# A change to a kernel

A Trainium2 kernel in Tile. Each change is traced through the code before it is run; then its result is given, and at the end why.

## The inputs

From the reference program:

~~~python
D_MODEL = 1024
BATCH = 1
SEQ = 1024
DEPTH = 1
DEC_BATCH = 1
DEC_SEQ = 32
PAST_LEN = 256
CHUNK = 64
HEAD_DIM = 64
H_MLSTM = 4
H_FOX = 8
G_GMLP = 4
D_MLSTM = H_MLSTM * HEAD_DIM
D_FOX = H_FOX * HEAD_DIM
D_GMLP = G_GMLP * HEAD_DIM
D_MIX = D_MLSTM + D_FOX + D_GMLP
MLP_CHUNK = 128
Q_BLOCK = 128
D_FF = ((8 * D_MODEL + 3 * 256 - 1) // (3 * 256)) * 256
IN_SIZES = (D_MLSTM, D_MLSTM, D_MLSTM, D_MLSTM, H_MLSTM, H_MLSTM, D_FOX, D_FOX, D_FOX, H_FOX, D_GMLP, D_GMLP)
N_IN = 4 * D_MLSTM + 2 * H_MLSTM + 3 * D_FOX + H_FOX + 2 * D_GMLP
ALPHA = (2 * DEPTH) ** 0.25
BETA = (8 * DEPTH) ** -0.25
LN_EPS = 1e-5
HN_EPS = 1e-6
FOX_SCALE = HEAD_DIM ** -0.5
kernel_name = "hybrid_mlstm_fox_gmlp_stream_step"
_drawn_inputs = setup_inputs
def setup_inputs(seed: int = 0) -> dict:
    key = jax.random.key(seed)
    ks = jax.random.split(key, 40)
    cnt = [0]
    def nk():
        cnt[0] += 1
        return ks[cnt[0] - 1]
    def nrm(shape, s=1.0):
        return s * jax.random.normal(nk(), shape, jnp.float32)
    def uni(shape, lo, hi):
        return jax.random.uniform(nk(), shape, jnp.float32, lo, hi)
    return {
        'x_prompt': nrm((BATCH, SEQ, D_MODEL)),
        'x_sample': nrm((DEC_BATCH, DEC_SEQ, D_MODEL)),
        'cache_fox_k': nrm((DEPTH, DEC_BATCH, PAST_LEN, H_FOX, HEAD_DIM)),
        'cache_fox_v': nrm((DEPTH, DEC_BATCH, PAST_LEN, H_FOX, HEAD_DIM)),
        'cache_fox_logf': jax.nn.log_sigmoid(3.5 + nrm((DEPTH, DEC_BATCH, PAST_LEN, H_FOX))),
        'state_mlstm_C': nrm((DEPTH, DEC_BATCH, H_MLSTM, HEAD_DIM, HEAD_DIM), 0.5),
        'state_mlstm_n': nrm((DEPTH, DEC_BATCH, H_MLSTM, HEAD_DIM), 0.5),
        'state_mlstm_m': nrm((DEPTH, DEC_BATCH, H_MLSTM)),
        'c_prompt': nrm((BATCH, D_MODEL)),
        'c_sample': nrm((DEC_BATCH, D_MODEL)),
        'w_ada': nrm((DEPTH, D_MODEL, 6 * D_MODEL), 0.5 * D_MODEL ** -0.5),
        'b_ada': nrm((DEPTH, 6 * D_MODEL), 0.05),
        'w_in': nrm((DEPTH, D_MODEL, N_IN), D_MODEL ** -0.5),
        'b_mlstm_i': nrm((DEPTH, H_MLSTM), 0.1),
        'b_mlstm_f': uni((DEPTH, H_MLSTM), 3.0, 6.0),
        'mlstm_norm_g': 1.0 + nrm((DEPTH, D_MLSTM), 0.05),
        'b_fox_f': uni((DEPTH, H_FOX), 2.0, 5.0),
        'gmlp_ln_g': 1.0 + nrm((DEPTH, D_GMLP), 0.05),
        'gmlp_ln_b': nrm((DEPTH, D_GMLP), 0.05),
        'gmlp_ws': nrm((DEPTH, G_GMLP, MLP_CHUNK, MLP_CHUNK), MLP_CHUNK ** -0.5),
        'gmlp_bs': 1.0 + nrm((DEPTH, G_GMLP, MLP_CHUNK), 0.1),
        'w_o': nrm((DEPTH, D_MIX, D_MODEL), BETA * D_MIX ** -0.5),
        'ln1_g': 1.0 + nrm((DEPTH, D_MODEL), 0.05),
        'ln1_b': nrm((DEPTH, D_MODEL), 0.05),
        'w_gate': nrm((DEPTH, D_MODEL, D_FF), D_MODEL ** -0.5),
        'w_up': nrm((DEPTH, D_MODEL, D_FF), D_MODEL ** -0.5),
        'w_down': nrm((DEPTH, D_FF, D_MODEL), BETA * D_FF ** -0.5),
        'ln2_g': 1.0 + nrm((DEPTH, D_MODEL), 0.05),
        'ln2_b': nrm((DEPTH, D_MODEL), 0.05),
    }
def setup_inputs(seed=0):
    import zlib
    import numpy as np
    out = dict(_drawn_inputs(seed))
    spreads = {}
    factors = {'cache_fox_logf': 31.829, 'mlstm_norm_g': 8.0, 'gmlp_bs': 3.118}
    for name, (base, spread) in spreads.items():
        noise = np.random.default_rng([zlib.crc32(name.encode()), seed]).standard_normal(out[name].shape)
        drawn = base * np.exp(spread * noise) if base else spread * noise
        out[name] = __import__('jax').numpy.asarray(drawn.astype(out[name].dtype))
    for name, factor in factors.items():
        out[name] = (out[name] * factor).astype(out[name].dtype)
    return out
~~~

## The kernel

This version passes the check below. Parts that the changes do not touch are left out, as marked.

~~~python
from contextlib import ExitStack
import concourse.bass as bass
import concourse.tile as tile
from concourse import mybir
from concourse.masks import make_causal_mask, make_identity, make_upper_triangular
F32 = mybir.dt.float32
F32R = mybir.dt.float32r
AF = mybir.ActivationFunctionType
ALU = mybir.AluOpType
AX = mybir.AxisListType
PSUM = bass.MemoryType.PSUM
DRAM = bass.MemoryType.DRAM
P = 128
D = 1024
KT = 8
S = 1024
T = 1056
NS = 32
PAST = 256
GO = (0, 512)
GN = (512, 544)
QD = 3
MM = (((0, 256), (256, 512)), ((0, 272), (272, 544)))
LN = MM
GROUPS = ((0, 3), (3, 3), (6, 4), (10, 4), (14, 4), (18, 4))
WOB = 5
RAW = 3
WB = 3
ALPHA = 2.0 ** 0.25
LN_EPS = 1e-5
HN_EPS = 1e-6
NEG = -1e30
def f(ap):
    return ap.bitcast(F32)
class Kernel:
    def __init__(self, ctx, tc, d):
        self.ctx, self.tc, self.nc, self.d = ctx, tc, tc.nc, d
        self.n = 0
        self.phase = "start"
    def pool(self, name, bufs=1, ctx=None, **kw):
        if "space" not in kw:
            kw["reuse_waits"] = "tile"
        return (ctx or self.ctx).enter_context(self.tc.tile_pool(name=name, bufs=bufs, **kw))
    def t(self, pool, shape, dt=F32, tag=None, bufs=None):
        self.n += 1
        kw = {} if bufs is None else {"bufs": bufs}
        return pool.tile(shape, dt, tag=tag, name=f"{self.phase}_{tag}_{self.n}", **kw)
    def load(self, out, in_):
        self.nc.sync.dma_start(out, in_)
    def store(self, out, in_):
        self.nc.sync.dma_start(out, in_)
    def weights(self, src, nk, ncol, eng=None):
        nc = self.nc
        out = []
        step = min(nk, 1056 // ncol)
        for k0 in range(0, nk, step):
            w = step * ncol
            raw = self.t(self.wp, [P, 1056], F32, "raw", RAW)
            self.load(raw[:, :w], src[:, k0 * ncol:k0 * ncol + w])
            hi = self.t(self.wp, [P, 1056], F32R, "whi", WB)
            lo = self.t(self.wp, [P, 1056], F32R, "wlo", WB)
            nc.scalar.copy(hi[:, :w], raw[:, :w])
            (eng or nc.vector).tensor_tensor(lo[:, :w], raw[:, :w], f(hi[:, :w]), ALU.subtract)
            for k in range(step):
                out.append((hi[:, k * ncol:(k + 1) * ncol], lo[:, k * ncol:(k + 1) * ncol]))
        return out
    def gemm(self, ps, w, cols, xh, xl, start=True, stop=True):
        nc = self.nc
        n = len(w)
        for k in range(n):
            hi, lo = w[k][0][:, cols], w[k][1][:, cols]
            nc.tensor.matmul(ps, hi, xh(k), start=start and k == 0, stop=False)
            nc.tensor.matmul(ps, hi, xl(k), start=False, stop=False)
            nc.tensor.matmul(ps, lo, xh(k), start=False, stop=stop and k == n - 1)
    def constants(self):
# ... lines 76 to 112 left out
        nc.scalar.activation(e, self.ct, AF.Exp, scale=-1.0)
# ... lines 114 to 119 left out
        self.sf = t([72, NS], "sf")
    def ada(self, u, pool, tag, bufs, ppool, ptag):
        self.phase = "ada"
        nc = self.nc
        ps = self.t(ppool, [P, 512], F32, ptag)
        for half in range(2):
            raw = self.t(pool, [P, 1056], F32, tag, bufs)[:, :1024]
            self.load(raw, self.d["w_ada"][u, :, half * 1024:(half + 1) * 1024])
            for k in range(4):
                nc.tensor.matmul(ps[32 * k:32 * k + 32, :256], self.c32[:, 4 * half + k, :],
                                 raw[:, k * 256:(k + 1) * 256], start=half == 0, stop=half == 1)
        a = self.t(self.pada, [P, 256], F32, "adas", 2)
        nc.scalar.copy(a, ps[:, :256])
        pt = ps[:, 256:512]
        for half in range(2):
            nc.tensor.transpose(pt[:, half * P:(half + 1) * P], a[:, half * P:(half + 1) * P], self.ident)
        m = self.t(self.pada, [P, 4], F32, "adam", 2)
        nc.vector.tensor_reduce(m.rearrange("p (h j) -> p h j", h=2), pt.rearrange(
            "p (h g j) -> p h j g", h=2, g=4)[:, :, 0:2, :], AX.X, ALU.add)
        self.ada_end(u, m)
    def ada_end(self, u, po):
        for half in range(2):
            self.nc.vector.tensor_scalar(self.mod[:, u, half, :], po[:, 2 * half:2 * half + 2],
                                         self.colp[:, 2 * u + half:2 * u + half + 1],
                                         1.0 if half == 1 or u >= 16 else 0.0, ALU.add, ALU.add)
        if u >= 16:
            self.nc.vector.tensor_scalar(self.mod[:, u], self.mod[:, u], 1.0 / ALPHA, None, ALU.mult)
    def ada_late(self, u):
        self.phase = "ada"
        nc = self.nc
        acc = self.t(self.pl, [P, 256], F32, "adac0", 2)
        acs = self.t(self.pl, [P, 512], F32, "adac1", 1)
        for half in range(2):
            raw = self.t(self.pl, [P, 1024], F32, "late", 2)
            self.load(raw, self.d["w_ada"][u, :, half * 1024:(half + 1) * 1024])
            for k in range(4):
                w, c = raw[:, k * 256:(k + 1) * 256], self.cs[:, 4 * half + k, 0:1]
                if half or k:
                    nc.vector.scalar_tensor_tensor(acc, w, c, acc, ALU.mult, ALU.add)
                else:
                    nc.vector.tensor_scalar(acc, w, c, None, ALU.mult)
            nc.gpsimd.tensor_tensor(raw.rearrange("p (k e) -> p k e", k=4), raw.rearrange("p (k e) -> p k e", k=4),
                                    self.cs[:, 4 * half:4 * half + 4, 1:2].to_broadcast([P, 4, 256]), ALU.mult)
            nc.gpsimd.tensor_tensor(acs if half == 0 else raw[:, :512], raw[:, :512], raw[:, 512:], ALU.add)
        nc.gpsimd.tensor_tensor(acs, acs, raw[:, :512], ALU.add)
        nc.gpsimd.tensor_tensor(acs[:, :256], acs[:, :256], acs[:, 256:], ALU.add)
        po = self.t(self.pt, [P, 512], F32, "t")
        for half in range(2):
            for i in range(2):
                nc.tensor.matmul(po[:, 2 * half + i:2 * half + i + 1],
                                 (acs if i else acc)[:, half * P:(half + 1) * P], self.one, start=True, stop=True)
        self.ada_end(u, po)
    def modcol(self, what, k):
        u, half = {"sh1": (k, 0), "sc1": (k, 1), "sh2": (8 + k, 0), "sc2": (8 + k, 1),
                   "g1": (16 + k // 2, k % 2), "g2": (20 + k // 2, k % 2)}[what]
        return [self.mod[:, u, half, j:j + 1] for j in range(2)]
    def parts(self, c, lo, hi):
        if c == 0 or hi <= 512:
            return ((lo, hi, 0),)
        return ((lo, 512, 0), (512, hi, 1)) if lo < 512 else ((lo, hi, 1),)
    def h1(self, k):
        nc = self.nc
# ... lines 182 to 187 left out
        for g in range(2):
            hi, lo = self.h1t[g]
            src = h[:, GO[g]:GO[g] + GN[g]]
            nc.scalar.copy(hi[:, k, :], src)
            nc.vector.tensor_tensor(lo[:, k, :], src, f(hi[:, k, :]), ALU.subtract)
        nc.scalar.copy(self.hs[:, k, 0:NS], h[:, S:])
        nc.vector.tensor_tensor(self.hs[:, k, NS:], h[:, S:], f(self.h1t[1][0][:, k, 512:]), ALU.subtract)
    def h1parts(self, o, n):
        g = o // 512
        o -= GO[g]
        return [lambda k, x=x: x[:, k, o:o + n] for x in self.h1t[g]]
    def ranges(self, groups):
        return [(GO[g] + a, b - a) for g in groups for a, b in MM[g]]
    def fm_unit(self, src, evac, groups=(0, 1)):
        self.phase = "fm"
        w = self.weights(src, KT, P)
        for o, n in self.ranges(groups):
            ps = self.t(self.pg, [P, 512], F32, "g")
            self.gemm(ps[:, :n], w, slice(0, P), *self.h1parts(o, n))
            evac(o, n, ps[:, :n])
    def fm_first(self, src, evac):
        self.phase = "fm"
        parts = [(m, o, n) for o, n in ((0, 512), (512, 272), (784, 272)) for m in range(2)]
        banks = [self.t(p, [P, 512], F32, x) for p, x in
                 ((self.pg, "g"), (self.pg, "g"), (self.pg, "g"), (self.pss, "s"), (self.pss, "s"), (self.po, "o"))]
        w = None
        self.ada(0, self.p0, "araw", 7, self.pt, "t")
        for k in range(KT):
            if k < KT - 1:
                self.ada(k + 1, self.p0, "araw", 7, self.pt, "t")
            self.h1(k)
            self.phase = "fm"
            if w is None:
                w = self.weights(src, KT, 256)
            for (m, o, n), ps in zip(parts, banks):
                h, l = self.h1parts(o, n)
                self.gemm(ps[:, :n], w[k:k + 1], slice(m * P, (m + 1) * P), lambda _: h(k), lambda _: l(k),
                          start=k == 0, stop=k == KT - 1)
        for (m, o, n), ps in zip(parts, banks):
            for x in range(0, n, 272):
                y = min(n, x + 272)
                evac[m](o + x, y - x, ps[:, x:y])
    def tm_unit(self, src, ncol, evac, tiles=range(9)):
        nc = self.nc
        self.phase = "tm"
        w = self.weights(src, KT, ncol)
        for tt in tiles:
            ps = self.t(self.pg, [P, 512], F32, "g")
            for k in range(KT):
                hi, lo = w[k]
                if tt < 8:
                    xh, xl = (x(k) for x in self.h1parts(tt * P, P))
                    nc.tensor.matmul(ps[:, :ncol], xh, hi, start=k == 0, stop=False)
                    nc.tensor.matmul(ps[:, :ncol], xh, lo, start=False, stop=False)
                    nc.tensor.matmul(ps[:, :ncol], xl, hi, start=False, stop=k == 7)
                else:
                    if k:
                        nc.tensor.matmul(ps[:32, :ncol], self.hs[:, k, 0:NS], lo, start=False, stop=False)
                    nc.tensor.matmul(ps[:64, :ncol], self.hs[:, k, :], hi, start=k == 0, stop=k == 7)
                    if k == 0:
                        nc.tensor.matmul(ps[:32, :ncol], self.hs[:, k, 0:NS], lo, start=False, stop=False)
            if tt < 8:
                evac(tt, ps, P)
            else:
                tmp = self.t(self.sm, [NS, 264], F32, "tmsum", 1)
                nc.scalar.copy(tmp[:, :ncol], ps[32:64, :ncol])
                r = self.t(self.sm, [NS, 264], F32, "tmres", 1)
                nc.vector.tensor_tensor(r[:, :ncol], ps[:32, :ncol], tmp[:, :ncol], ALU.add)
                evac(tt, r, NS) if evac != self.evac_gmlp else evac(tt, r, NS, ps)
    def evac_v(self, half):
        nc = self.nc
        def evac(tt, ps, n):
            nc.vector.tensor_copy(self.G[:n, tt, 8 * half:8 * half + 8], ps[:n, 256:264])
            cols = slice(256 * half, 256 * half + 256)
            if tt == 8:
                nc.vector.tensor_copy(self.vs[:, cols], ps[:n, :256])
                self.store(self.d["o_vs"][:, cols], self.vs[:, cols])
                return
            raw = self.t(self.sm, [P, 256], F32, "traw", 2)
            nc.scalar.copy(raw, ps[:, :256])
            self.store(self.d["o_v"][tt * P:(tt + 1) * P, cols], raw)
            hl = self.t(self.sm, [P, 4, 2, 64], F32R, "vhl", 2)
            src = ps[:, :256].rearrange("p (h e) -> p h e", h=4)
            nc.vector.tensor_copy(hl[:, :, 0, :], src)
            nc.vector.tensor_tensor(hl[:, :, 1, :], src, f(hl[:, :, 0, :]), ALU.subtract)
            self.store(self.dv[:, tt, 512 * half:512 * half + 512],
                       f(hl).rearrange("p h two e -> p (h two e)"))
        return evac
    def evac_raw(self, dst):
        nc = self.nc
        def evac(tt, ps, n):
            if tt < 8:
                raw = self.t(self.sm, [P, 256], F32, "traw", 2)
                nc.scalar.copy(raw, ps[:, :256])
                self.store(dst[:, tt, :], raw)
            else:
                self.store(dst[:n, tt, :], ps[:n, :256])
        return evac
    def rstd(self, out, var, eps, sp, tag, bufs=1):
        nc = self.nc
        nc.scalar.activation(out, var, AF.Ln, bias=eps)
        nc.scalar.activation(out, out, AF.Exp, scale=-0.5)
        v = self.t(sp, list(out.shape), F32, tag, bufs)
        nc.vector.scalar_tensor_tensor(v, var, eps, out, ALU.add, ALU.mult)
        nc.vector.tensor_tensor(v, v, out, ALU.mult)
        nc.vector.tensor_scalar(v, v, -0.5, 1.5, ALU.mult, ALU.add)
        nc.vector.tensor_tensor(out, out, v, ALU.mult)
    def evac_gv(self, tt, ps, n):
        nc = self.nc
        st = self.t(self.sm, [P, 6], F32, "bst", 2)
# ... lines 298 to 307 left out
        if tt == 8:
            self.store(self.d["o_vn"], v[:n])
    def evac_qk(self, h):
        nc = self.nc
        def evac(o, n, ps):
            hi = self.t(self.sm, [P, 272], F32R, "qkh", 3)
            lo = self.t(self.sm, [P, 272], F32R, "qkl", 2)
            kr = self.t(self.sm, [P, 272], F32, "qkr", 3)
            nc.scalar.activation(hi[:, :n], ps, AF.Copy, scale=self.qsc)
            nc.vector.scalar_tensor_tensor(lo[:, :n], ps, self.qsc, f(hi[:, :n]), ALU.mult, ALU.subtract)
            nc.gpsimd.tensor_tensor(kr[:, :n], f(hi[:, :n]), f(lo[:, :n]), ALU.add)
            self.store(self.dqh[h, :, o:o + n], f(hi[:, :n]))
            self.store(self.dql[h, :, o:o + n], f(lo[:, :n]))
            self.store(self.d["o_kT"][h, :, o:o + n], kr[64:, :n])
            if o + n == T:
                nc.gpsimd.tensor_copy(self.qks[:, h, :], kr[:, n - NS:n])
        return evac
    def evac_mqk(self, i, scale):
        nc = self.nc
        def evac(o, n, ps):
            r = self.t(self.sm, [P, 272], F32, "qkr", 3)
            nc.scalar.activation(r[:, :n], ps, AF.Copy, scale=scale)
            self.store(self.dmqk[:, i, o:o + n], r[:, :n])
        return evac
    def gates(self):
        self.phase = "gates"
# ... lines 334 to 392 left out
        src = rb[0:4]
# ... lines 394 to 400 left out
        A = src
        M = tmp[1] if A is tmp[0] else tmp[0]
        m0 = t([4, 10], "m0")
# ... lines 404 to 439 left out
        ctx.close()
    def mlstm_states(self):
        nc, d = self.nc, self.d
        self.C = self.t(self.cst, [P, 2, 130], F32, "C")
        self.Cs = self.t(self.cst, [P, 2, 130], F32, "Cs")
        for x in (self.C, self.Cs):
            nc.gpsimd.memset(x, 0.0)
        for i in range(2):
            r = slice(64 * i, 64 * i + 64)
            self.load(self.Cs[r, :, 65 * i:65 * i + 64], d["state_C"][r])
            self.load(self.Cs[r, :, 65 * i + 64:65 * i + 65], d["state_n"][r].unsqueeze(2))
        self.d0c = self.t(self.cst, [P, 2, 9], F32, "d0c")
        for i in range(2):
            src = self.dd0.rearrange("(a two) j -> two a j", two=2)[i]
            self.load(self.d0c[64 * i:64 * i + 64], src.partition_broadcast(64))
        nc.scalar.activation(self.d0c, self.d0c, AF.Exp)
    def mlstm(self, j):
        self.phase = "mlstm"
        nc, mx = self.nc, self.mx
        L = P if j < 8 else NS
        C = self.C if j < 8 else self.Cs
        o = j * P
        t = lambda shape, tag, bufs=1: self.t(mx, shape, F32, tag, bufs)
        qk = t([P, 4, P], "mqk", 1)
        self.load(qk[:, :, :L], self.dmqk[:, :, o:o + L])
        qb = t([P, 2, 2, P], "mqb")
        nc.gpsimd.memset(qb, 0.0)
        for a in range(2):
            r = slice(64 * a, 64 * a + 64)
            self.load(qb[r, :, a, :L], self.dmqk[r, 0:2, o:o + L])
        v = t([P, 4, 65], "mv1", 1)
        nc.gpsimd.memset(v[:, :, 64:65], 1.0)
        self.load(v[:L, :, 0:64], self.dmv[:L, j, :].rearrange("p (h e) -> p h e", h=4))
        mo = t([P, 256], "mo", 1)
        self.load(mo[:L], self.dmo[:L, j, :])
        mb = t([P, 4, P], "mb", 1)
        self.load(mb[:L, :, :L], self.dM[:, j, :L].partition_broadcast(L))
        col = self.col[:, j]
        nc.scalar.activation(mo[:L], mo[:L], AF.Exp, scale=-1.0)
        nc.scalar.activation(mo[:L], mo[:L], AF.Ln, bias=self.one[:L])
        nc.scalar.activation(mo[:L], mo[:L], AF.Exp, scale=-1.0)
        nc.gpsimd.tensor_tensor(mo[:L], mo[:L], self.rowp[:L, 16:272], ALU.mult)
        w = t([P, 4, P], "mw")
        for h in range(4):
            nc.vector.scalar_tensor_tensor(w[:L, h, :L], mb[:L, h, :L], col[:L, 0, h:h + 1],
                                           self.maskbig[:L, :L], ALU.subtract, ALU.max)
        nc.scalar.activation(w[:L, :, :L], w[:L, :, :L], AF.Exp, scale=-1.0)
        st = self.t(self.pss, [P, 512], F32, "s")
        for i in range(2):
            nc.tensor.matmul(st[:L, 256 * i:256 * i + 256].rearrange("p (a q) -> p a q", a=2)[:, :, :L],
                             qk[:, 2 + i, :L], qb[:, i, :, :L], start=True, stop=True)
        nc.vector.tensor_tensor(w[:L, :, :L], st[:L].rearrange("p (h q) -> p h q", h=4)[:, :, :L], w[:L, :, :L], ALU.mult)
        kt = self.t(self.pt, [P, 512], F32, "t")
        for i in range(2):
            nc.tensor.transpose(kt[:L, i * P:(i + 1) * P], qk[:, 2 + i, :L], self.ident)
        kw = t([P, 4, 64], "mkw")
        nc.vector.tensor_tensor(kw[:L], kt[:L, :256].rearrange("p (h e) -> p h e", h=4),
                                col[:L, 3, :].unsqueeze(2).to_broadcast([L, 4, 64]), ALU.mult)
        nd = self.t(self.pss, [P, 512], F32, "s")
        for h in range(4):
            nc.tensor.matmul(nd[:L, 65 * h:65 * h + 65], w[:L, h, :L], v[:L, h, :], start=True, stop=True)
        tot = t([P, 4, 65], "mtot")
        if j:
            qi = self.t(self.pss, [P, 512], F32, "s")
            for i in range(2):
                nc.tensor.matmul(qi[:L, 130 * i:130 * i + 130], qk[:, i, :L], C[:, i, :], start=True, stop=True)
            nc.vector.tensor_tensor(tot[:L], qi[:L, :260].rearrange("p (h e) -> p h e", h=4),
                                    col[:L, 1, :].unsqueeze(2).to_broadcast([L, 4, 65]), ALU.mult)
            nc.vector.tensor_tensor(tot[:L], nd[:L, :260].rearrange("p (h e) -> p h e", h=4), tot[:L], ALU.add)
        else:
            nc.vector.tensor_copy(tot[:L], nd[:L, :260].rearrange("p (h e) -> p h e", h=4))
        dc = self.t(self.pss, [P, 512], F32, "s")
        for i in range(2):
            nc.tensor.matmul(dc[:, 130 * i:130 * i + 130], kw[:L, 2 * i:2 * i + 2, :].rearrange("p h e -> p (h e)"),
                             v[:L, 2 * i:2 * i + 2, :].rearrange("p h e -> p (h e)"), start=True, stop=True)
        for i in range(2):
            for a in range(2):
                r, q = slice(64 * a, 64 * a + 64), slice(65 * a, 65 * a + 65)
                s = dc[r, 130 * i + 65 * a:130 * i + 65 * a + 65]
                if j:
                    nc.vector.scalar_tensor_tensor(C[r, i, q], C[r, i, q], self.d0c[r, i, j:j + 1], s, ALU.mult, ALU.add)
                else:
                    nc.vector.tensor_copy(C[r, i, q], s)
        if j >= 7:
            oc, on = ("o_C", "o_n") if j == 7 else ("o_Cs", "o_ns")
            for a in range(2):
                r = slice(64 * a, 64 * a + 64)
                self.store(self.d[oc][r], C[r, :, 65 * a:65 * a + 64])
                self.store(self.d[on][r].unsqueeze(2), C[r, :, 65 * a + 64:65 * a + 65])
        den = t([P, 4], "mden")
        nc.vector.scalar_tensor_tensor(den[:L], tot[:L, :, 64], -1.0, tot[:L, :, 64], ALU.mult, ALU.max)
        nc.vector.tensor_tensor(den[:L], den[:L], col[:L, 2, :], ALU.max)
        nc.vector.reciprocal(den[:L], den[:L])
        bc = lambda x: x[:L].unsqueeze(2).to_broadcast([L, 4, 64])
        hm = t([P, 4, 64], "mhm")
        nc.vector.tensor_tensor(hm[:L], tot[:L, :, 0:64], bc(den), ALU.mult)
        mu = t([P, 4], "mmu")
        nc.vector.tensor_reduce(mu[:L], hm[:L], AX.X, ALU.add)
        nc.vector.tensor_scalar(mu[:L], mu[:L], 1.0 / 64, None, ALU.mult)
        nc.vector.tensor_tensor(hm[:L], hm[:L], bc(mu), ALU.subtract)
        sq = t([P, 4, 64], "msq")
        nc.scalar.activation(sq[:L], hm[:L], AF.Square)
        var = t([P, 4], "mvar")
        nc.vector.tensor_reduce(var[:L], sq[:L], AX.X, ALU.add)
        nc.vector.tensor_scalar(var[:L], var[:L], 1.0 / 64, None, ALU.mult)
        rs = t([P, 4], "mrs")
        self.rstd(rs[:L], var[:L], self.eps6[:L], mx, "mrt")
        nc.vector.tensor_tensor(hm[:L], hm[:L], bc(rs), ALU.mult)
        nc.vector.tensor_tensor(hm[:L], hm[:L], mo[:L].rearrange("p (h e) -> p h e", h=4), ALU.mult)
        self.to_mix(hm.rearrange("p h e -> p (h e)"), j, L, 0, mx)
    def to_mix(self, x, j, L, k0, pool, bank=None):
        nc = self.nc
        ps = bank or self.t(self.pt, [P, 512], F32, "t")
        for i in range(2):
            nc.tensor.transpose(ps[:, i * P:i * P + L], x[:L, i * P:(i + 1) * P], self.ident[:L, :L])
        s = self.t(pool, [P, 2, P], F32, "mixs", 2)
        nc.scalar.copy(s[:, :, :L], ps[:, :256].rearrange("p (i q) -> p i q", i=2)[:, :, :L])
        c = min(j // 4, 1)
        o = j * P - GO[c]
        self.store(self.dmix[c][:, k0:k0 + 2, o:o + L], s[:, :, :L])
    def evac_gmlp(self, tt, ps, n, bank=None):
        nc = self.nc
        vn = self.t(self.sm, [P, 256], F32, "gvn", 2)
        self.load(vn[:n], self.dvn[:n, tt, :])
        u = self.t(self.sm, [P, 256], F32, "traw", 2)
        nc.scalar.copy(u[:n], ps[:n, :256])
        bank = bank or ps
        z = bank[:, 256:512]
        for g in range(4):
# ... lines 569 to 575 left out
    def fox(self, h, chunks):
        self.phase = "fox"
        mx = self.mx
        q0, q1 = chunks[0][0] * P, (chunks[-1][-1] + 1) * P
        nq, nk, nb = q1 - q0, q1, q1 // P
        t = lambda shape, dt, tag, bufs: self.t(mx, shape, dt, tag, bufs)
        b = self.foxbufs
        k1 = t([P, nk], F32R, "k1", b[0])
        qp = t([P, nq], F32R, "qp", b[1])
        k2 = t([68, nk], F32R, "k2", b[2])
        q2 = t([68, nq], F32R, "q2", b[1])
        v = t([P, nb, P], F32R, "v", b[3])
        qs = slice(q0, q1)
        self.load(f(qp[0:64]), self.dqh[h, 0:64, qs])
        self.load(f(qp[64:128]), self.dql[h, 0:64, qs])
        self.load(f(k1[0:64]), self.dqh[h, 64:128, :nk])
        self.load(f(k1[64:128]), self.dqh[h, 64:128, :nk])
        self.load(f(q2[0:64]), self.dqh[h, 0:64, qs])
        self.load(f(q2[64:68]), self.dfs[h, 2:6, qs])
        self.load(f(k2[0:64]), self.dql[h, 64:128, :nk])
        self.load(f(k2[64:68]), self.dfs[h, 0:4, :nk])
        self.load(f(v), self.dv[:, :nb, h * P:(h + 1) * P])
        for tiles in chunks:
            o = tiles[0] * P - q0
            n = len(tiles) * P
            self.fox_chunk(h, tiles, nk, n, k1, k2, qp[:, o:o + n], q2[:, o:o + n], v)
    def fox_chunk(self, h, tiles, W, nq, k1, k2, qp, q2, v):
        nc, mx = self.nc, self.mx
        nb = tiles[-1] + 1
        t = lambda shape, dt, tag, bufs: self.t(mx, shape, dt, tag, bufs)
        probs = []
        for i in tiles:
            n = (i + 1) * P
            qc = slice((i - tiles[0]) * P, (i - tiles[0] + 1) * P)
            half = n if n <= 512 else (n // 2 + 127) // 128 * 128
            cuts = [(0, half)] + ([(half, n)] if half < n else [])
            mxs = self.t(mx, [P, 2], F32, "fmx", 3)
            sums = self.t(mx, [P, 2], F32, "fsm", 3)
            pr = t([P, W], F32, "p", 4)
            banks = []
            for x, (lo, hi) in enumerate(cuts):
                s = self.t(self.pss, [P, 512], F32, "s")
                w = hi - lo
                nc.tensor.matmul(s[:, :w], qp[:, qc], k1[:, lo:hi], start=True, stop=False)
                nc.tensor.matmul(s[:, :w], q2[:, qc], k2[:, lo:hi], start=False, stop=True)
                if hi == n:
                    nc.vector.tensor_tensor(s[:, w - P:w], s[:, w - P:w], self.maskneg, ALU.add)
                nc.vector.tensor_reduce(mxs[:, x:x + 1], s[:, :w], AX.X, ALU.max, negate=True)
                banks.append(s)
            if len(cuts) > 1:
                nc.vector.tensor_tensor(mxs[:, 0:1], mxs[:, 0:1], mxs[:, 1:2], ALU.min)
            for x, (lo, hi) in enumerate(cuts):
                nc.scalar.activation(pr[:, lo:hi], banks[x][:, :hi - lo], AF.Exp, bias=mxs[:, 0:1],
                                     accum_out=sums[:, x:x + 1])
            if len(cuts) > 1:
                nc.vector.tensor_tensor(sums[:, 0:1], sums[:, 0:1], sums[:, 1:2], ALU.add)
            nc.vector.reciprocal(sums[:, 0:1], sums[:, 0:1])
            nc.vector.tensor_scalar(pr[:, :n], pr[:, :n], sums[:, 0:1], None, ALU.mult)
            probs.append(pr)
        o = self.t(self.po, [P, 512], F32, "o")
        full = tiles[0] + 1
        order = [0] + list(range(full, nb)) + list(range(1, full))
        held = None
        for x, b in enumerate(order):
            first = max(0, b - tiles[0])
            ps = self.t(self.pt, [P, 512], F32, "t")
            lo = first * P
            for y in range(first, len(tiles)):
                nc.tensor.transpose(ps[:, y * P:(y + 1) * P], probs[y][:, b * P:(b + 1) * P], self.ident)
            ph = t([P, max(nq, 384)], F32R, "pth", 3)
            pl = t([P, nq], F32R, "ptl", 2)
            nc.scalar.copy(ph[:, lo:nq], ps[:, lo:nq])
            nc.vector.tensor_tensor(pl[:, lo:nq], ps[:, lo:nq], f(ph[:, lo:nq]), ALU.subtract)
            nc.tensor.matmul(o[:, :nq] if b == 0 else o[0:64, lo:nq], v[:, b, :] if b == 0 else v[:, b, 0:64],
                             pl[:, lo:nq], start=b == 0, stop=False)
            if b == 0 and full == 1:
                held = ph
            else:
                nc.tensor.matmul(o[:, lo:nq], v[:, b, :], ph[:, lo:nq], start=False, stop=full > 1 and x == nb - 1)
        if held is not None:
            nc.tensor.matmul(o[:, :nq], v[:, 0, :], held[:, :nq], start=False, stop=True)
        tmp = t([64, nq], F32, "fo", 1)
        r = t([64, nq], F32, "fr", 1)
        nc.scalar.copy(tmp[:, :nq], o[64:128, :nq])
        nc.vector.tensor_tensor(r[:, :nq], o[0:64, :nq], tmp[:, :nq], ALU.add)
        c = tiles[0] // 4
        o = tiles[0] * P - GO[c]
        self.store(self.dmix[c][64 * (h % 2):64 * (h % 2) + 64, 2 + h // 2, o:o + nq], r[:, :nq])
    def fox_sample(self):
        self.phase = "foxs"
        nc, d = self.nc, self.d
        t = lambda shape, tag, bufs=1, dt=F32: self.t(self.mx, shape, dt, tag, bufs)
        N = PAST + NS
        lf = t([P, 2, 8], "lfc")
        self.load(lf, d["cache_lf"])
        lp = t([P, 2, 96], "q2", self.foxbufs[1])
        nc.gpsimd.memset(lp, 0.0)
        nc.vector.tensor_copy(lp[:, :, 64:72], lf)
        ps = self.t(self.pt, [P, 512], F32, "t")
# ... lines 675 to 677 left out
        F = fr[64:72, 0, :]
# ... lines 679 to 693 left out
        for g in range(2):
# ... lines 695 to 730 left out
            self.store(self.dmix[1][:, 2 + 2 * g:4 + 2 * g, 512:544], res)
    def ln_begin(self, eng):
        t = lambda tag: self.t(self.pn, [P, 544], F32, tag, 2)
        return {"zs": t("zs"), "qs": t("qs"), "pv": t("pv"), "eng": eng}
    def ln_pivot(self, st, z, sl):
        nc = self.nc
        ps = self.t(self.pt, [P, 512], F32, "t")
        n = sl.stop - sl.start
        nc.tensor.matmul(ps[:, :n], self.ones8, z[:, 0, sl], start=True, stop=True)
        nc.scalar.copy(st["pv"][:, sl], ps[:, :n])
        nc.vector.tensor_tensor(z[:, 0, sl], z[:, 0, sl], st["pv"][:, sl], ALU.subtract)
    def ln_sum(self, st, z, m, sl):
        nc = self.nc
        if m == 0:
            nc.scalar.activation(st["qs"][:, sl], z[:, 0, sl], AF.Square)
            return
        sq = self.t(self.p2, [P, 272], F32, "tmp", 4)[:, :sl.stop - sl.start]
        nc.scalar.activation(sq, z[:, m, sl], AF.Square)
        st["eng"].tensor_tensor(st["zs"][:, sl], z[:, 0, sl] if m == 1 else st["zs"][:, sl], z[:, m, sl], ALU.add)
        nc.vector.tensor_tensor(st["qs"][:, sl], st["qs"][:, sl], sq, ALU.add)
# ... lines 751 to 762 left out
        nc.scalar.activation(r, r, AF.Exp, scale=-0.5)
# ... lines 764 to 769 left out
    KORDER = (2, 3, 4, 5, 0, 1, 6, 7)
    def operand(self, c, pool):
        self.hh[c], self.hl[c] = ({a: self.t(pool, [P, KT, b - a], F32R, f"{x}{a}", 1) for a, b in MM[c]}
                                  for x in ("ah", "al"))
    def wo_mix(self, c, ks):
        self.phase = f"wo{c}"
        nc = self.nc
        for a, b in MM[c]:
            for k in ks:
                r = self.t(self.p2, [P, 272], F32, "tmp", 4)[:, :b - a]
                self.load(r, self.dmix[c][:, k, a:b])
                nc.scalar.copy(self.hh[c][a][:, k], r)
                nc.vector.tensor_tensor(self.hl[c][a][:, k], r, f(self.hh[c][a][:, k]), ALU.subtract)
    def wo_res(self, c, pool):
        z = self.z[c] = self.t(pool, [P, KT, GN[c]], F32, f"z{c}", 1)
        for k in range(KT):
            self.load(z[:, k], self.d["xT"][k, :, GO[c]:GO[c] + GN[c]])
    def wo(self, c, st, cuts, eng):
        self.phase = f"wo{c}"
        nc, z, hh, hl = self.nc, self.z[c], self.hh[c], self.hl[c]
# ... lines 790 to 803 left out
    def sublayer_end(self, c, z, m, ps, gate, st, a, b):
        sl = slice(a, b)
        if st and m:
            self.nc.gpsimd.tensor_tensor(z[:, m, sl], z[:, m, sl], st["pv"][:, sl], ALU.subtract)
        g = self.modcol(gate, m)
        for x, y, i in self.parts(c, a, b):
            self.nc.vector.scalar_tensor_tensor(z[:, m, x:y], ps[:, x - a:y - a], g[i], z[:, m, x:y],
                                                ALU.mult, ALU.add)
        if st:
            if m == 0:
                self.ln_pivot(st, z, sl)
            self.ln_sum(st, z, m, sl)
    def ln1(self, c, st, a, b):
        self.phase = f"lna{c}"
# ... lines 818 to 831 left out
    def ln_consts(self):
        nc = self.nc
        self.lng = self.t(self.cst, [P, KT, 2], F32, "lng")
        self.lnb = self.t(self.cst, [P, KT, 2], F32, "lnb")
        for i in range(2):
            nc.vector.tensor_tensor(self.lng[:, :, i], self.colp[:, 48:56], self.mod[:, 8:16, 1, i], ALU.mult)
            nc.vector.tensor_tensor(self.lnb[:, :, i], self.colp[:, 56:64], self.mod[:, 8:16, 1, i], ALU.mult)
            nc.vector.tensor_tensor(self.lnb[:, :, i], self.lnb[:, :, i], self.mod[:, 8:16, 0, i], ALU.add)
    def up(self, c, j, act, pool, cuts):
        self.phase = f"up{c}"
# ... lines 842 to 873 left out
    def down(self, c, g, act, cuts, st=None, kept=None):
        j0, nj = GROUPS[g]
        for m in range(KT):
# ... lines 877 to 879 left out
            elif m % 2 == 0:
                w = self.weights(self.d["w_dn"][m // 2][:, j0 * 256:(j0 + nj) * 256], nj, 256)
            for a, b in cuts:
                p = self.t((self.pg, self.pu)[m % 2], [P, 512], F32, self.utag[m % 2])
                self.gemm(p[:, :b - a], w, slice(m % 2 * P, m % 2 * P + P), lambda k: act[j0 + k][0][:, a:b],
                          lambda k: act[j0 + k][1][:, a:b])
                self.sublayer_end(c, self.z[c], m, p, "g2", st, a, b)
    def ln2(self, c, ranges, tail=False):
        self.phase = f"lnb{c}"
        nc, z = self.nc, self.z[c]
        stats = [self.ln_stats(st, slice(a, b)) for st, a, b in ranges]
        for (r, e), (_, a, b) in zip(stats, ranges):
            for k in range(KT):
                zk = z[:, k, a:b]
                nc.vector.tensor_tensor(zk, zk, r, ALU.mult)
                (nc.gpsimd if k % 3 == 1 else nc.vector).tensor_tensor(zk, zk, e, ALU.add)
                g, o = self.colp[:, 64 + k:65 + k], self.colp[:, 72 + k:73 + k]
                if tail and k % 3 == 2:
                    nc.vector.tensor_scalar(zk, zk, g, o, ALU.mult, ALU.add)
                else:
                    nc.scalar.activation(zk, zk, AF.Identity, bias=o, scale=g)
                self.store(self.d["o_yT"][k, :, GO[c] + a:GO[c] + b], zk)
    def mixers(self):
        for h in range(8):
            self.fox(h, ((4, 5), (6, 7)))
            if h in (1, 3, 5, 6, 7):
                self.mlstm(self.nextm)
                self.nextm += 1
        self.fox_sample()
    def run(self):
        nc, d = self.nc, self.d
        dr = self.pool("dr", space=DRAM)
        t = lambda shape, tag: self.t(dr, shape, F32, tag)
        self.dqh = t([8, P, T], "dqh")
        self.dql = t([8, P, T], "dql")
        self.dv = t([P, 8, 1024], "dv")
        self.dmqk = t([P, 4, T], "dmqk")
        self.dmv = t([P, 9, 256], "dmv")
        self.dmo = t([P, 9, 256], "dmo")
        self.dvn = t([P, 9, 256], "dvn")
        self.dfs = t([8, 6, S], "dfs")
        self.dsf = t([8, 2, PAST + NS], "dsf")
        self.dM = t([4, 9, P], "dM")
        self.dd0 = t([4, 9], "dd0")
        self.dmix = [t([P, KT, GN[c]], f"dmix{c}") for c in range(2)]
        self.pg = self.pool("pg", 3, space=PSUM)
        self.pt = self.pool("pt", 2, space=PSUM)
        s3 = ExitStack()
        self.pss = self.pool("pss", 2, ctx=s3, space=PSUM)
        self.po = self.pool("po", 1, ctx=s3, space=PSUM)
        self.wp = self.pool("wp")
# ... lines 931 to 941 left out
        self.col = self.t(self.cst, [P, 9, 4, 4], F32, "col")
        w2, w3 = d["w_in"], d["w_in_f"]
        s0 = ExitStack()
        self.p0 = self.pada = self.pool("p0", ctx=s0)
        self.c32 = self.t(self.cst, [P, KT, 32], F32, "c32")
        nc.vector.memset(self.c32, 0.0)
        nc.vector.tensor_copy(self.c32[:, :, 0:2], self.cs)
        self.fm_first(w2[0], [self.evac_mqk(i, 1.0) for i in range(2)])
        s0.close()
        self.load(self.rowp, d["rowp"])
        self.load(self.wsp, d["wsT"])
        for g in range(4):
            nc.gpsimd.tensor_tensor(self.wsp[:, g, :], self.wsp[:, g, :], self.tri, ALU.mult)
        sl = ExitStack()
        self.pl = self.pool("pl", ctx=sl)
        w1 = d["w_in_v"]
        rest = list(range(16, 20)) + list(range(8, 16))
        def more(n):
            for u in rest[:n]:
                self.ada_late(u)
            del rest[:n]
        def qk(h):
            self.fm_unit(w3[2 + h], self.evac_qk(h), (0, 1) if h < QD else (0,))
            self.fox(h, ((0, 1, 2, 3),))
            more(1)
        self.tm_unit(w1[0], 264, self.evac_v(0))
        more(1)
        self.tm_unit(w1[1], 264, self.evac_v(1))
        self.gates()
        more(1)
        s2 = ExitStack()
        self.mx = self.pool("mx0", ctx=s2)
        self.foxbufs = (2, 1, 1, 2)
        qk(0)
        qk(1)
        for i in range(2):
            self.fm_unit(w3[i], self.evac_mqk(2 + i, 0.125))
        self.mlstm_states()
        qk(2)
        self.tm_unit(w2[1], 256, self.evac_raw(self.dmv))
        qk(3)
        self.tm_unit(w2[2], 256, self.evac_raw(self.dmo))
        for h in range(4, 8):
            qk(h)
            self.mlstm(h - 4)
        more(16)
        self.nextm = 4
        s2.close()
        sl.close()
        self.ph = self.pool("ph")
        self.pz = self.pool("pz")
        self.p2 = self.pada = self.pool("p2")
        self.hh, self.hl, self.z = {}, {}, {}
        self.wo_res(0, self.pz)
        self.operand(0, self.ph)
        self.wo_mix(0, self.KORDER[:6])
        for tiles in (range(4), range(4, 9)):
            self.tm_unit(w2[3], 256, self.evac_gv, tiles)
            self.tm_unit(w2[4], 256, self.evac_gmlp, tiles)
        s6.close()
        self.wo_mix(0, self.KORDER[6:])
        self.pn = self.pool("pn")
        self.ln_consts()
        st = self.ln_begin(nc.gpsimd)
        for cut in MM[0]:
            self.wo(0, st, (cut,), nc.vector)
        self.operand(0, self.ph)
        for a, b in MM[0]:
            self.ln1(0, st, a, b)
        for h in range(QD, 8):
            self.fm_unit(w3[2 + h], self.evac_qk(h), (1,))
        s1.close()
        s4 = ExitStack()
# ... lines 1015 to 1018 left out
        pa = self.pool("pa0", ctx=s5)
        self.pu, self.utag = self.pg, "gg"
        act = {}
        last = len(GROUPS) - 1
# ... lines 1023 to 1060 left out
def build(tc, d):
    with ExitStack() as ctx:
        Kernel(ctx, tc, d).run()
_OUTS = {
# ... lines 1065 to 1068 left out
def _layout(inputs):
# ... lines 1070 to 1072 left out
    def units(w, ncol):
        K, N = w.shape
        return w.reshape(K // 128, 128, N // ncol, ncol).transpose(2, 1, 0, 3).reshape(N // ncol, 128, -1)
# ... lines 1076 to 1095 left out
    mq, mk, mv, mo, mi, mf, fq, fk, fv, ff, gu, gv = np.split(
        w, np.cumsum([256, 256, 256, 256, 4, 4, 512, 512, 512, 8, 256]).tolist(), axis=1)
    a["w_in_v"] = np.concatenate([units(np.concatenate([fv[:, :256], mi, mf], axis=1), 264),
                                  units(np.concatenate([fv[:, 256:], ff], axis=1), 264)], axis=0)
    qk = np.stack([fq.reshape(1024, 8, 64), fk.reshape(1024, 8, 64)], axis=2).reshape(1024, 1024)
# ... lines 1101 to 1114 left out
def _collect(r):
    import numpy as np
    y = r["o_yT"].reshape(1024, 1056).T
    k = r["o_kT"].transpose(2, 0, 1)
    v = r["o_v"].reshape(1, 1, 1024, 8, 64)
    def state(C, n, m):
        return (C.transpose(1, 0, 2).reshape(1, 1, 4, 64, 64), n.T.reshape(1, 1, 4, 64), m.reshape(1, 1, 4))
    out = (y[None, :1024], y[None, 1024:], k[None, None, :1024], v, r["o_lf"].reshape(1, 1, 1024, 8),
           *state(r["o_C"], r["o_n"], r["o_m"]),
           k[None, None, 1024:], r["o_vs"].reshape(1, 1, 32, 8, 64), r["o_lfs"].reshape(1, 1, 32, 8),
           *state(r["o_Cs"], r["o_ns"], r["o_ms"]), r["o_vn"].reshape(1, 1, 32, 256))
    return tuple(np.ascontiguousarray(z) for z in out)
def program(arrays):
    import concourse.bacc as bacc
    nc = bacc.Bacc("TRN2", target_bir_lowering=False, num_devices=1)
    d = {k: nc.dram_tensor(k, v.shape, mybir.dt.from_np(v.dtype), kind="ExternalInput").ap()
         for k, v in arrays.items()}
    for k, s in _OUTS.items():
        d[k] = nc.dram_tensor(k, s, F32, kind="ExternalOutput").ap()
    with tile.TileContext(nc, schedule_with_timeline_sim=True) as tc:
        build(tc, d)
    return nc
def kernel(**inputs):
    from concourse.bass_utils import run_bass_kernel_spmd
    arrays = _layout(inputs)
    nc = program(arrays)
    r = run_bass_kernel_spmd(nc, [arrays], core_ids=[0])
    return _collect(r.results[0])
~~~

## The check

Each version is built for the chip and then run in the instruction-level simulator with its race detector on. The run must end, and the outputs must be finite and agree with the reference within bounds. A version can fail by a data race, a semaphore race, a deadlock, NaN or inf, wrong values, a read of memory that it has not written, or a refusal by the build. The simulator fills memory that was never written with NaN and refuses most reads of bytes that still belong to an earlier tile. Tile gives a tile its slot at its first write; tiles of one tag take their slots in the order in which the code first writes them, while other ready work may be reordered; a deadlock over slots is found when the kernel is built.

## Change 1, to the kernel above

~~~diff
--- before.py
+++ after.py
@@ -19,17 +19,27 @@
 PAST = 256
 GO = (0, 512)
 GN = (512, 544)
-QD = 3
+QD = 2
 MM = (((0, 256), (256, 512)), ((0, 272), (272, 544)))
 LN = MM
 GROUPS = ((0, 3), (3, 3), (6, 4), (10, 4), (14, 4), (18, 4))
 WOB = 5
+ORDER = "q0 f0 a q1 f1 a q2 f2 a k0 k1 s q3 f3 a v q4 f4 a q5 f5 a o m0 q6 f6 a m1 q7 f7 m2 a m3"
+ADAPOS = 3
+GENG = (1, 1, 1, 1)
+FP = (0, 0)
 RAW = 3
 WB = 3
 ALPHA = 2.0 ** 0.25
 LN_EPS = 1e-5
 HN_EPS = 1e-6
 NEG = -1e30
+def weave(*parts):
+    parts = list(parts)
+    while parts:
+        for p in list(parts):
+            if next(p, parts) is parts:
+                parts.remove(p)
 def f(ap):
     return ap.bitcast(F32)
 class Kernel:
@@ -144,13 +154,20 @@
                                          1.0 if half == 1 or u >= 16 else 0.0, ALU.add, ALU.add)
         if u >= 16:
             self.nc.vector.tensor_scalar(self.mod[:, u], self.mod[:, u], 1.0 / ALPHA, None, ALU.mult)
-    def ada_late(self, u):
+    def ada_late(self, u, alt=False):
         self.phase = "ada"
         nc = self.nc
-        acc = self.t(self.pl, [P, 256], F32, "adac0", 2)
-        acs = self.t(self.pl, [P, 512], F32, "adac1", 1)
+        if alt:
+            acc = self.t(self.pada, [P, 256], F32, "adas", 2)
+        else:
+            acc = self.t(self.pl, [P, 256], F32, "adac0", 2)
+            acs = self.t(self.pl, [P, 512], F32, "adac1", 1)
         for half in range(2):
-            raw = self.t(self.pl, [P, 1024], F32, "late", 2)
+            if alt:
+                raw = self.t(self.wp, [P, 1056], F32, "raw", RAW)[:, :1024]
+                acs = acs if half else raw[:, :512]
+            else:
+                raw = self.t(self.pl, [P, 1024], F32, "late", 2)
             self.load(raw, self.d["w_ada"][u, :, half * 1024:(half + 1) * 1024])
             for k in range(4):
                 w, c = raw[:, k * 256:(k + 1) * 256], self.cs[:, 4 * half + k, 0:1]
@@ -198,9 +215,9 @@
         return [lambda k, x=x: x[:, k, o:o + n] for x in self.h1t[g]]
     def ranges(self, groups):
         return [(GO[g] + a, b - a) for g in groups for a, b in MM[g]]
-    def fm_unit(self, src, evac, groups=(0, 1)):
+    def fm_unit(self, src, evac, groups=(0, 1), eng=None):
         self.phase = "fm"
-        w = self.weights(src, KT, P)
+        w = self.weights(src, KT, P, eng)
         for o, n in self.ranges(groups):
             ps = self.t(self.pg, [P, 512], F32, "g")
             self.gemm(ps[:, :n], w, slice(0, P), *self.h1parts(o, n))
@@ -227,10 +244,10 @@
             for x in range(0, n, 272):
                 y = min(n, x + 272)
                 evac[m](o + x, y - x, ps[:, x:y])
-    def tm_unit(self, src, ncol, evac, tiles=range(9)):
+    def tm_unit(self, src, ncol, evac, tiles=range(9), eng=None):
         nc = self.nc
         self.phase = "tm"
-        w = self.weights(src, KT, ncol)
+        w = self.weights(src, KT, ncol, eng)
         for tt in tiles:
             ps = self.t(self.pg, [P, 512], F32, "g")
             for k in range(KT):
@@ -479,6 +496,8 @@
         nc.scalar.activation(mo[:L], mo[:L], AF.Ln, bias=self.one[:L])
         nc.scalar.activation(mo[:L], mo[:L], AF.Exp, scale=-1.0)
         nc.gpsimd.tensor_tensor(mo[:L], mo[:L], self.rowp[:L, 16:272], ALU.mult)
+        yield
+        self.phase = "mlstm"
         w = t([P, 4, P], "mw")
         for h in range(4):
             nc.vector.scalar_tensor_tensor(w[:L, h, :L], mb[:L, h, :L], col[:L, 0, h:h + 1],
@@ -489,12 +508,16 @@
             nc.tensor.matmul(st[:L, 256 * i:256 * i + 256].rearrange("p (a q) -> p a q", a=2)[:, :, :L],
                              qk[:, 2 + i, :L], qb[:, i, :, :L], start=True, stop=True)
         nc.vector.tensor_tensor(w[:L, :, :L], st[:L].rearrange("p (h q) -> p h q", h=4)[:, :, :L], w[:L, :, :L], ALU.mult)
+        yield
+        self.phase = "mlstm"
         kt = self.t(self.pt, [P, 512], F32, "t")
         for i in range(2):
             nc.tensor.transpose(kt[:L, i * P:(i + 1) * P], qk[:, 2 + i, :L], self.ident)
         kw = t([P, 4, 64], "mkw")
         nc.vector.tensor_tensor(kw[:L], kt[:L, :256].rearrange("p (h e) -> p h e", h=4),
                                 col[:L, 3, :].unsqueeze(2).to_broadcast([L, 4, 64]), ALU.mult)
+        yield
+        self.phase = "mlstm"
         nd = self.t(self.pss, [P, 512], F32, "s")
         for h in range(4):
             nc.tensor.matmul(nd[:L, 65 * h:65 * h + 65], w[:L, h, :L], v[:L, h, :], start=True, stop=True)
@@ -508,6 +531,8 @@
             nc.vector.tensor_tensor(tot[:L], nd[:L, :260].rearrange("p (h e) -> p h e", h=4), tot[:L], ALU.add)
         else:
             nc.vector.tensor_copy(tot[:L], nd[:L, :260].rearrange("p (h e) -> p h e", h=4))
+        yield
+        self.phase = "mlstm"
         dc = self.t(self.pss, [P, 512], F32, "s")
         for i in range(2):
             nc.tensor.matmul(dc[:, 130 * i:130 * i + 130], kw[:L, 2 * i:2 * i + 2, :].rearrange("p h e -> p (h e)"),
@@ -526,6 +551,8 @@
                 r = slice(64 * a, 64 * a + 64)
                 self.store(self.d[oc][r], C[r, :, 65 * a:65 * a + 64])
                 self.store(self.d[on][r].unsqueeze(2), C[r, :, 65 * a + 64:65 * a + 65])
+        yield
+        self.phase = "mlstm"
         den = t([P, 4], "mden")
         nc.vector.scalar_tensor_tensor(den[:L], tot[:L, :, 64], -1.0, tot[:L, :, 64], ALU.mult, ALU.max)
         nc.vector.tensor_tensor(den[:L], den[:L], col[:L, 2, :], ALU.max)
@@ -546,6 +573,8 @@
         self.rstd(rs[:L], var[:L], self.eps6[:L], mx, "mrt")
         nc.vector.tensor_tensor(hm[:L], hm[:L], bc(rs), ALU.mult)
         nc.vector.tensor_tensor(hm[:L], hm[:L], mo[:L].rearrange("p (h e) -> p h e", h=4), ALU.mult)
+        yield
+        self.phase = "mlstm"
         self.to_mix(hm.rearrange("p h e -> p (h e)"), j, L, 0, mx)
     def to_mix(self, x, j, L, k0, pool, bank=None):
         nc = self.nc
@@ -598,7 +627,7 @@
         for tiles in chunks:
             o = tiles[0] * P - q0
             n = len(tiles) * P
-            self.fox_chunk(h, tiles, nk, n, k1, k2, qp[:, o:o + n], q2[:, o:o + n], v)
+            yield from self.fox_chunk(h, tiles, nk, n, k1, k2, qp[:, o:o + n], q2[:, o:o + n], v)
     def fox_chunk(self, h, tiles, W, nq, k1, k2, qp, q2, v):
         nc, mx = self.nc, self.mx
         nb = tiles[-1] + 1
@@ -630,8 +659,13 @@
             if len(cuts) > 1:
                 nc.vector.tensor_tensor(sums[:, 0:1], sums[:, 0:1], sums[:, 1:2], ALU.add)
             nc.vector.reciprocal(sums[:, 0:1], sums[:, 0:1])
-            nc.vector.tensor_scalar(pr[:, :n], pr[:, :n], sums[:, 0:1], None, ALU.mult)
+            if FP[tiles[0] // 4]:
+                nc.scalar.activation(pr[:, :n], pr[:, :n], AF.Copy, scale=sums[:, 0:1])
+            else:
+                nc.vector.tensor_scalar(pr[:, :n], pr[:, :n], sums[:, 0:1], None, ALU.mult)
             probs.append(pr)
+            yield
+            self.phase = "fox"
         o = self.t(self.po, [P, 512], F32, "o")
         full = tiles[0] + 1
         order = [0] + list(range(full, nb)) + list(range(1, full))
@@ -652,6 +686,8 @@
                 held = ph
             else:
                 nc.tensor.matmul(o[:, lo:nq], v[:, b, :], ph[:, lo:nq], start=False, stop=full > 1 and x == nb - 1)
+            yield
+            self.phase = "fox"
         if held is not None:
             nc.tensor.matmul(o[:, :nq], v[:, 0, :], held[:, :nq], start=False, stop=True)
         tmp = t([64, nq], F32, "fo", 1)
@@ -901,9 +937,9 @@
                 self.store(self.d["o_yT"][k, :, GO[c] + a:GO[c] + b], zk)
     def mixers(self):
         for h in range(8):
-            self.fox(h, ((4, 5), (6, 7)))
+            weave(self.fox(h, ((4, 5), (6, 7))))
             if h in (1, 3, 5, 6, 7):
-                self.mlstm(self.nextm)
+                weave(self.mlstm(self.nextm))
                 self.nextm += 1
         self.fox_sample()
     def run(self):
@@ -960,10 +996,6 @@
             for u in rest[:n]:
                 self.ada_late(u)
             del rest[:n]
-        def qk(h):
-            self.fm_unit(w3[2 + h], self.evac_qk(h), (0, 1) if h < QD else (0,))
-            self.fox(h, ((0, 1, 2, 3),))
-            more(1)
         self.tm_unit(w1[0], 264, self.evac_v(0))
         more(1)
         self.tm_unit(w1[1], 264, self.evac_v(1))
@@ -972,19 +1004,27 @@
         s2 = ExitStack()
         self.mx = self.pool("mx0", ctx=s2)
         self.foxbufs = (2, 1, 1, 2)
-        qk(0)
-        qk(1)
-        for i in range(2):
-            self.fm_unit(w3[i], self.evac_mqk(2 + i, 0.125))
-        self.mlstm_states()
-        qk(2)
-        self.tm_unit(w2[1], 256, self.evac_raw(self.dmv))
-        qk(3)
-        self.tm_unit(w2[2], 256, self.evac_raw(self.dmo))
-        for h in range(4, 8):
-            qk(h)
-            self.mlstm(h - 4)
-        more(16)
+        def emit(x):
+            eng = nc.gpsimd if x[-1] == "p" else nc.vector
+            x = x.rstrip("p")
+            i = int(x[1:] or 0)
+            if x[0] == "f":
+                return self.fox(i, ((0, 1, 2, 3),))
+            if x[0] == "m":
+                return self.mlstm(i)
+            if x[0] == "q":
+                self.fm_unit(w3[2 + i], self.evac_qk(i), (0, 1) if i < QD else (0,), eng)
+            elif x[0] == "k":
+                self.fm_unit(w3[i], self.evac_mqk(2 + i, 0.125), eng=eng)
+            elif x[0] == "s":
+                self.mlstm_states()
+            elif x[0] == "a":
+                more(1)
+            else:
+                self.tm_unit(w2["-vo".index(x)], 256, self.evac_raw((None, self.dmv, self.dmo)["-vo".index(x)]), eng=eng)
+            return ()
+        for x in ORDER.split():
+            weave(*[iter(emit(y)) for y in x.split("+")])
         self.nextm = 4
         s2.close()
         sl.close()
@@ -995,9 +1035,16 @@
         self.wo_res(0, self.pz)
         self.operand(0, self.ph)
         self.wo_mix(0, self.KORDER[:6])
-        for tiles in (range(4), range(4, 9)):
-            self.tm_unit(w2[3], 256, self.evac_gv, tiles)
-            self.tm_unit(w2[4], 256, self.evac_gmlp, tiles)
+        def tail_ada():
+            for u in rest:
+                self.ada(u, self.wp, "raw", RAW, self.pg, "g")
+        for i in range(4):
+            if i == ADAPOS:
+                tail_ada()
+            self.tm_unit(w2[3 + i % 2], 256, (self.evac_gv, self.evac_gmlp)[i % 2], range(4 * (i // 2), 4 + i // 2 * 5),
+                         nc.gpsimd if GENG[i] else nc.vector)
+        if ADAPOS == 4:
+            tail_ada()
         s6.close()
         self.wo_mix(0, self.KORDER[6:])
         self.pn = self.pool("pn")
~~~

### Trace

1. The hunks in order.
   - Constants: `QD` goes from 3 to 2. `ORDER`, `ADAPOS = 3`, `GENG`, `FP` and the helper `weave` are new.
   - `ada_late` gains an `alt` branch (tags `adas`, `raw`).
   - `fm_unit` and `tm_unit` gain `eng`, passed on to `weights`.
   - `mlstm`, `fox` and `fox_chunk` gain `yield`. The `pr` scaling gains an `FP` branch.
   - `mixers` wraps its calls in `weave`.
   - `run` replaces `qk` and its straight list by `emit` over `ORDER`, and `more(16)` goes.
   - The gmlp section becomes four `tm_unit` calls with `nc.gpsimd`, plus `tail_ada` (tags `raw` in `wp`, `g` in `pg`, `adas`/`adam` in `pada`).

2. Does `weave` drain every generator? `next(p, parts) is parts` is true only at exhaustion, because a bare `yield` gives None. The exhausted part is removed and the loop continues until `parts` is empty. For `()` the iterator ends at once. `mixers` and `emit` both pass fresh generators, and `fox` uses `yield from`, so the body of `fox_chunk` runs. The call to `mixers` itself is in left-out lines. No printed caller of `fox` or `mlstm` remains unconsumed.

3. Does interleaving change slot order? No token in `ORDER` contains "+", so each `weave` holds one part, and `mixers` also weaves one at a time. The emitted instructions of one `fox` or `mlstm` keep their old sequence. `self.phase` only feeds names. With `pss` at 2 slots, `po` at 1 and `pr` at 4, the demands inside one call are those of the sequential text, with no second holder.

4. Token parsing by hand. "q0" gives i = 0 and `fm_unit(w3[2], evac_qk(0), (0, 1), nc.vector)`. "k1" gives `w3[1]` with `evac_mqk(3, 0.125)`. "s" gives `int("" or 0)` = 0 and the states. "v" gives index 1 in "-vo", hence `w2[1]` and `dmv`. "o" gives index 2, `w2[2]` and `dmo`. "m3" gives `mlstm(3)`. No token ends in "p". These match the removed calls.

5. Does `m0` read anything before it is written? It reads `dmqk` planes 0 and 1 (from `fm_first`), planes 2 and 3 (k0, k1), `dmv` (v), `dmo` (o), `C` and `d0c` (s), and `dM` and `col` (gates). In `ORDER`, k0, k1, s, v and o all precede m0. Then m1, m2, m3 follow in rising order, `nextm = 4`, and `mixers` runs 4 to 8 at h = 1, 3, 5, 6, 7. The recurrence on `C` keeps its order.

6. `QD = 2` moves the second token half of h = 2 later. `q2` now writes only columns 0 to 511 of `dqh[2]`. `f2` has chunk (0, 1, 2, 3), so q0 = 0, q1 = 512 and nk = 512; it reads no further. The later `range(QD, 8)` starts at 2 and writes 512 to 1055 with group 1, including `qks[:, 2]`, since o + n = 512 + 544 = 1056 = T at the last cut. That precedes `s1.close()`. The h1 operands of group 1 were already read there for h = 3. h = 0 and 1 are complete early; every head is covered exactly once per half.

7. Count of ada units. `rest` holds 16 to 19 then 8 to 15, twelve in all. `more(1)` runs twice before the loop; `ORDER` has "a" after f0, f1, f2, f3, f4, f5, f6 and m2, eight times. Ten are done, leaving 14 and 15. Does anyone read `mod[:, 14]` or `mod[:, 15]` before `tail_ada`? `ln_consts` reads `mod[:, 8:16]`, after the four-call loop. g1 reads 16 to 19, done first. With `ADAPOS = 3`, the tail runs before the i = 3 call, so removal of `more(16)` is covered.

8. Is `ada` equivalent to `ada_late` for u = 14? `c32[:, :, 0:2]` is copied from `cs` in `cst`, which remains open because `ln_consts` allocates from it. The matmuls put group k on partitions 32k to 32k+31, columns 0 to 255, both halves accumulating. The `a` copy, two transposes and the reduce over g give four columns ordered (half, j). `ada_end` reads `po[:, 2 * half:2 * half + 2]`, the same layout as `ada_late`'s `2 * half + i`. It adds 1 for half 1, with no division by ALPHA since u < 16.

9. PSUM bits in this bank. The four starts target four different quadrants, and the Trainium skill's PSUM page says a first matmul clears the bank only on the quadrants it writes, so no group clears another. The transposes clear bits over the bank, but columns 0 to 255 are already copied to `a`, which the transposes need as input. No later accumulation continues in that bank. All 128 partitions of columns 0 to 255 are written, as c32 is 32 wide and zero-filled.

10. Slots in the tail. Each u takes two `raw` tiles in turn out of 3, the first consumed by its four matmuls with no wait on the second. `g` has 3 slots and one is held per u. `adas` and `adam` have 2. The preceding `tm_unit` released its `raw` after the hi and lo computation. Does anything hold a slot that waits on a later tile? `ada` ends with `m` consumed, so no circle forms.

11. Space. `pada` is `p2` by then, so `adas` (2 × 1 KiB) and `adam` belong to `p2`. Whether left-out lines already call `ada` with it for units 20 to 23 is not visible; at most growth is about 2 KiB, and the total cannot be formed.

12. `GENG` sends `lo = raw - hi` to GpSimd. All three operands are SBUF tiles in `wp`; GpSimd's ban is on PSUM only, per the Trainium skill's PSUM page, and Tile orders ScalarE's `hi` before it. The two-input arithmetic is the fp32 subtract as before; GpSimd's shared read port with VectorE costs time only. The F32R tile's dtype is unchanged.

13. Index of the gmlp loop. i = 0 and 1 give `range(0, 4)`; i = 2 and 3 give `range(4, 9)`. Weights `w2[3]`, `w2[4]` alternate, with `evac_gv` before `evac_gmlp` on the same tiles, as before. The test `evac != self.evac_gmlp` compares bound methods by equality, so the tuple entry still passes `ps` for tile 8.

14. Dormant branches: `FP` is (0, 0), and tiles[0] // 4 is 0 or 1, in range; the VectorE multiply stays. `alt` is never true. In the default branch `acs` is allocated before use.

15. Weighing: the riskiest new access is the late `ada` in `p2` and `pg`, closed by `c32` staying in `cst` and by `ln_consts` coming after the loop. The residual risk is the unseen `p2` total. The forecast is a pass.

Verdict before the run: it passes the check (chance of passing: 90 in 100).

### Result

The version passed the check.

## Why change 1 passed

A near version deadlocked:

~~~text
DeadlockException: Deadlock detected!
Tile mlstm_mqk_794_4208 (needed by I-4209, InstDMACopy from kernel.py::59) is waiting for a slot of tag 'mqk' of pool 'mx0' (bufs=1); all of that tag's slots are held by mlstm_mqk_789_4191.
Tile mlstm_mw_801_4235 (needed by I-4236, InstTensorScalarPtr from kernel.py::503) is waiting for a slot of tag 'mw' of pool 'mx0' (bufs=1); all of that tag's slots are held by mlstm_mw_799_4225.
Tile mlstm_mv1_796_4214 (needed by I-4215, InstMemset from kernel.py::488) is waiting for a slot of tag 'mv1' of pool 'mx0' (bufs=1); all of that tag's slots are held by mlstm_mv1_791_4197.
[cut]
~~~

From that version to this one:

~~~diff
--- before.py
+++ after.py
@@ -25,7 +25,7 @@
 GROUPS = ((0, 3), (3, 3), (6, 4), (10, 4), (14, 4), (18, 4))
 WOB = 5
-ORDER = "q0 f0 a q1 f1 a q2 f2 a k0 k1 s q3 f3 a v q4 f4 a q5 f5 a o q6 f6+m0 a q7 f7+m1 a m2+m3"
+ORDER = "q0 f0 a q1 f1 a q2 f2 a k0 k1 s q3 f3 a v q4 f4 a q5 f5 a o m0 q6 f6 a m1 q7 f7 m2 a m3"
 ADAPOS = 3
-GENG = (0, 0, 0, 0)
+GENG = (1, 1, 1, 1)
 FP = (0, 0)
 RAW = 3
@@ -216,7 +216,7 @@
     def ranges(self, groups):
         return [(GO[g] + a, b - a) for g in groups for a, b in MM[g]]
-    def fm_unit(self, src, evac, groups=(0, 1)):
+    def fm_unit(self, src, evac, groups=(0, 1), eng=None):
         self.phase = "fm"
-        w = self.weights(src, KT, P)
+        w = self.weights(src, KT, P, eng)
         for o, n in self.ranges(groups):
             ps = self.t(self.pg, [P, 512], F32, "g")
@@ -1006,4 +1006,6 @@
         self.foxbufs = (2, 1, 1, 2)
         def emit(x):
+            eng = nc.gpsimd if x[-1] == "p" else nc.vector
+            x = x.rstrip("p")
             i = int(x[1:] or 0)
             if x[0] == "f":
@@ -1012,7 +1014,7 @@
                 return self.mlstm(i)
             if x[0] == "q":
-                self.fm_unit(w3[2 + i], self.evac_qk(i), (0, 1) if i < QD else (0,))
+                self.fm_unit(w3[2 + i], self.evac_qk(i), (0, 1) if i < QD else (0,), eng)
             elif x[0] == "k":
-                self.fm_unit(w3[i], self.evac_mqk(2 + i, 0.125))
+                self.fm_unit(w3[i], self.evac_mqk(2 + i, 0.125), eng=eng)
             elif x[0] == "s":
                 self.mlstm_states()
@@ -1020,5 +1022,5 @@
                 more(1)
             else:
-                self.tm_unit(w2["-vo".index(x)], 256, self.evac_raw((None, self.dmv, self.dmo)["-vo".index(x)]))
+                self.tm_unit(w2["-vo".index(x)], 256, self.evac_raw((None, self.dmv, self.dmo)["-vo".index(x)]), eng=eng)
             return ()
         for x in ORDER.split():
~~~

The place most open to breaking is the new generator form of `mlstm` and `fox`, which lets two of them be emitted alternately. Every tile that `mlstm` takes through its local `t` (`mqk`, `mw`, `mv1` among them) has one slot in `mx0`, so two calls in progress at once cannot both hold a `mqk`, a `mw` or a `mv1`.

The line that keeps it right is `ORDER = "... o m0 q6 f6 a m1 q7 f7 m2 a m3"`: no token holds a "+", so `weave(*[iter(emit(y)) for y in x.split("+")])` receives one part and drains it before the next token. Each `mlstm` is then emitted whole, as in the old `self.mlstm(h - 4)`.

The near version ended with "m2+m3". There the second call's opening tiles come before the first call's later reads. The message shows it: `mlstm_mqk_794` waits for the only slot, held by `mlstm_mqk_789`, and likewise `mw` and `mv1`. The first call still reads `qk` in the `qi` matmuls, three `yield`s later. By the printed code that closes a circle: `qi` takes tag `s` of `pss` after the second call's `st`, and that `st` needs the second call's `qk`. The pair is m2 and m3: both names are `mlstm`, the numbers 789 and 794 lie exactly the five opening tiles of one call apart, and only that token joins two such calls; the cut message does not print the whole cycle. The rule, one slot per tag and first writes in code order, comes from the stated check and the message. `GENG` and `eng` choose only an engine for `weights`.

On a chip. No chip run of this version is shown, and a pass in the simulator leaves that open.

The trace in hindsight. Step 3 decided it: "No token in `ORDER` contains "+"", so each `weave` holds one part. It checked `pss`, `po` and `pr`, but did not name the one-slot `mx0` tags `mqk`, `mw` and `mv1` that make two joined `mlstm` calls impossible.

One step has a false detail. Step 5 says that `m0` reads `C` and `d0c`, but with j = 0 both branches on `if j:` skip those reads, and `mlstm(0)` only writes `C`. Its conclusion stands, because `mlstm(0)` still needs the `C` tile that s makes, and s precedes m0.

The ada recount holds: 2 + 8 = 10 of 12, leaving 14 and 15. Step 11's doubt about `p2` space rested on left-out lines; the pass settles that the build found room.

To carry over. When straight-line emission becomes generators that can be interleaved, check for each joined pair whether both write tiles of the same one-slot tag before the first has made its last read.
